# A change to a kernel

A Trainium2 kernel in raw Bass. Each change is traced through the code before it is run; then its result is given, and at the end why.

## The inputs

From the reference program:

~~~python
D_MODEL = 1024
BATCH = 1
SEQ = 1024
DEPTH = 1
GRID_W = 64
CTX_LEN = 256
D_MIX = D_MODEL
D_MLSTM = D_MIX // 2
D_CONV = D_MIX - D_MLSTM
M_HEADS = 4
V_DIM = D_MLSTM // M_HEADS
QK_DIM = V_DIM // 2
D_QK = M_HEADS * QK_DIM
N_GATES = 4 * M_HEADS
CHUNK = 128
CONV_WIDTH = 31
N_EXPERTS = 64
TOP_K = 8
D_EXPERT = D_MODEL // 4
D_SHARED = D_EXPERT
ROUTE_SCALE = 2.5
EXPERT_BLOCK = 128
EPS = 1e-6
IN_SPLITS = (D_QK, 2 * D_QK, 2 * D_QK + D_MLSTM, 2 * D_QK + 2 * D_MLSTM,
             2 * D_QK + 2 * D_MLSTM + N_GATES, 2 * D_QK + 2 * D_MLSTM + N_GATES + D_CONV)
D_IN = 2 * D_QK + 2 * D_MLSTM + N_GATES + 2 * D_CONV
CHUNK_2 = 64
LEFT_CHUNKS = 8
BAND = LEFT_CHUNKS + 1
ATTN_HEADS = 8
HEAD_DIM = 64
D_ATTN = ATTN_HEADS * HEAD_DIM
MAX_REL = 256
REL_FUTURE = CHUNK_2 - 1
N_REL = REL_FUTURE + MAX_REL + 1
D_SSM = D_MODEL // 2
SSM_GROUP = 16
SSM_GROUPS = D_SSM // SSM_GROUP
SSM_STATE = 64
STEP_MIN = 0.001
STEP_MAX = 0.1
N_BRANCH = 2
N_GROUPS = 4
TOP_K_2 = 2
def setup_inputs(seed=0):
    out = dict(first_inputs(seed))
    for name, value in second_inputs(seed + 1).items():
        if name != "x":
            out[name + "_2"] = value
    return out
def setup_inputs(seed=0):
    import zlib
    import numpy as np
    out = dict(_drawn_inputs(seed))
    spreads = {}
    factors = {'conv_ln_b': 2.819,
     'mix_norm_gain_2': 3.657,
     'b_gate_2': 8.0,
     'q_gain_2': 8.0,
     'k_gain_2': 5.985,
     'rel_bias_2': 5.44,
     'ssm_lambda_re_2': 64.0,
     'ssm_log_step_2': 18.887,
     'ssm_b_re_2': 31.728,
     'ssm_b_im_2': 24.624,
     'ssm_c_re_2': 28.848,
     'ssm_c_im_2': 24.952,
     'b_glu_2': 23.275,
     'group_bias_2': 46.705,
     'expert_bias_2': 33.413,
     'ssm_lambda_im_2': 6.289,
     'ffn_norm_gain_2': 4.721}
    for name, (base, spread) in spreads.items():
        noise = np.random.default_rng([zlib.crc32(name.encode()), seed]).standard_normal(out[name].shape)
        drawn = base * np.exp(spread * noise) if base else spread * noise
        out[name] = jnp.asarray(drawn.astype(out[name].dtype))
    for name, factor in factors.items():
        out[name] = (out[name] * factor).astype(out[name].dtype)
    return out
~~~

## The kernel

This version passes the check below. Parts that the changes do not touch are left out, as marked.

~~~python
import math
from contextlib import ExitStack
import concourse.bass as bass
from concourse import mybir
F32 = mybir.dt.float32
F32R = mybir.dt.float32r
I32 = mybir.dt.int32
ACT = mybir.ActivationFunctionType
ALU = mybir.AluOpType
AX_X = mybir.AxisListType.X
P = 128
D = 1024
KD = D // P
T = 1024
NT = T // P
# ... lines 16 to 35 left out
class Chain:
    def __init__(self, nc, name):
        self.sem, self.n = nc.alloc_semaphore(name), 0
    def then(self, ins):
        self.n += 1
        return ins.then_inc(self.sem, 1)
    def wait(self, eng):
        eng.wait_ge(self.sem, self.n)
    def link(self, eng, ins):
        self.then(ins)
        self.wait(eng)
# ... lines 47 to 50 left out
    s.nc, s.A, s.out = nc, A, out
    sb = lambda name, shape, dt=F32: nc.alloc_sbuf_tensor(name, shape, dt)
    s.psum = nc.alloc_psum_tensor("psum", [P, 8 * 512], F32)
    s.bank = [s.psum[:, i * 512:(i + 1) * 512] for i in range(8)]
    s.ident = sb("ident", [P, P])
    s.ones = sb("ones", [P, P])
# ... lines 57 to 80 left out
def sem(s, name):
    s.sems.append(s.nc.alloc_semaphore(name))
    return s.sems[-1]
# ... lines 84 to 87 left out
def here(s):
# ... lines 89 to 91 left out
class Opening:
    def __init__(self, s):
# ... lines 94 to 103 left out
        self.landed = [sem(s, f"norm_landed{i}") for i in range(n)]
# ... lines 105 to 114 left out
        return self.s.x[:, i, :] if i < NT else self.s.ctx_tok[:, i - NT, :]
    def piece(self, i):
        return slice(32 * i, 32 * i + 2)
# ... lines 118 to 128 stand in the diff
        sp.wait_ge(self.ada_done, 1)
        for t in range(NC):
            sp.dma_start(s.ctx_tok[:, t, :], A["ctx"][0, t * P:(t + 1) * P, :]).then_inc(self.landed[NT + t], 16)
        s.mixer_weights.load(sp, 1, C_QK, "qk")
    def constants(self, pool):
        s, c = self.s, self.s.pool_c
        c.then(pool.memset(s.ident[:, :], 0.0))
        c.then(pool.memset(s.ones[:, :], 1.0))
        c.then(pool.memset(s.tri_le[:, :], 1.0))
        c.then(pool.memset(s.tri_ge[:, :], 1.0))
        c.wait(pool)
        pool.affine_select(out=s.ident[:, :], in_=s.ident[:, :], compare_op=ALU.not_equal, fill=1.0,
                           base=0, pattern=[[-1, P]], channel_multiplier=1).then_inc(self.consts_set, 1)
        pool.affine_select(out=s.tri_le[:, :], in_=s.tri_le[:, :], compare_op=ALU.is_ge, fill=0.0,
                           base=0, pattern=[[1, P]], channel_multiplier=-1).then_inc(self.consts_set, 1)
        pool.affine_select(out=s.tri_ge[:, :], in_=s.tri_ge[:, :], compare_op=ALU.is_ge, fill=0.0,
                           base=0, pattern=[[-1, P]], channel_multiplier=1).then_inc(self.consts_set, 1)
# ... lines 146 to 198 left out
    def squares_act(self, act, part):
        for i in self.PARTS[part][1::2]:
            act.wait_ge(self.landed[i], 16)
            if i >= 2:
                act.wait_ge(self.summed_a, i // 2)
            act.activation(self.sq[:, 0, :], self.tile(i), ACT.Square, accum_out=self.ss[:, i:i + 1]).then_inc(self.summed_a, 1)
    def squares_dve(self, dve, part):
        for i in self.PARTS[part][0::2]:
            dve.wait_ge(self.landed[i], 16)
            if i >= 2:
                dve.wait_ge(self.summed_v, i // 2)
            dve.scalar_tensor_tensor(self.sq[:, 1, :], self.tile(i), 1.0, self.tile(i), ALU.mult, ALU.mult,
                                     accum_out=self.ss[:, i:i + 1]).then_inc(self.summed_v, 1)
    def columns(self, ap, part):
        return ap[:, self.PARTS[part].start:self.PARTS[part].stop]
    def inverse(self, dve, part):
        half = self.PARTS[part].stop // 2
        dve.wait_ge(self.summed_a, half)
        dve.wait_ge(self.summed_v, half)
        ss = self.columns(self.ss, part)
        self.s.dve_c.link(dve, dve.tensor_scalar(ss, ss, 1.0 / D, EPS, ALU.mult, ALU.add))
        dve.reciprocal(ss, ss).then_inc(self.inverted, 1)
    def root(self, act, part):
        act.wait_ge(self.inverted, part + 1)
        act.activation(self.columns(self.rs, part), self.columns(self.ss, part), ACT.Sqrt).then_inc(self.rooted, 1)
    def scale_dve(self, dve, part):
        dve.wait_ge(self.rooted, part + 1)
        for i in self.PARTS[part][0::2]:
            dve.tensor_scalar(self.tile(i), self.tile(i), self.rs[:, i:i + 1], None, ALU.mult).then_inc(self.scaled_v, 1)
    def scale_act(self, act, part):
        act.wait_ge(self.rooted, part + 1)
        for i in self.PARTS[part][1::2]:
            act.activation(self.tile(i), self.tile(i), ACT.Copy, scale=self.rs[:, i:i + 1]).then_inc(self.scaled_a, 1)
    def scalar_first(self, act):
        s, A, v1, v2 = self.s, self.s.A, self.v1, self.v2
# ... lines 234 to 250 left out
        for r, n in ((16, "q_gain_2"), (17, "k_gain_2")):
            for h in range(2):
                vec(v2[r:r + 1, h * 64:h * 64 + 64], A[n])
# ... lines 254 to 266 stand in the diff
        self.scale_act(act, 1)
    def vector_first(self, dve):
        s, c = self.s, self.s.dve_c
        dve.wait_ge(self.consts_set, 3)
        dve.wait_ge(self.vecs_turned, 1)
# ... lines 272 to 282 stand in the diff
            to = split(s.mod[:, i])
            got = s.bank[1][:, 32:64].rearrange("p (m i h j) -> p i h m j", i=2, h=2, j=2)[:, i]
            column = lambda v: split(s.vec[:, v:v + KD].rearrange("p (m o) -> p m o", o=1).to_broadcast([P, KD, 2]))
# ... lines 286 to 293 stand in the diff
        self.scale_dve(dve, 1)
class LaterSections:
    TILES, KH = 8, KD // 2
    def __init__(self, s, at, slots, products, part, gain_row):
        self.s, self.at, self.slots, self.products, self.part, self.gain_row = s, at, slots, products, part, gain_row
# ... lines 299 to 302 left out
    def load(self, pool):
        A, s = self.s.A, self.s
        src = A["w_ada"][0].rearrange("(h k p) n -> h p k n", p=P, h=2)
        for h in range(2):
            c0 = (2 + 3 * h) * D
            pool.dma_start(s.gpost[:, h, :], A["b_ada"][0:1, c0:c0 + D].to_broadcast([P, D])).then_inc(self.rows_in, 16)
        n_gain = 0
        for q in range(2 * self.TILES):
# ... lines 311 to 318 left out
            if kh == 0 and (2 + j // 2) % 3 == 2:
# ... lines 320 to 322 left out
                pool.dma_start(self.gain_row[:, j % 2, :], A[name][0:1, (j % 2) * 512:(j % 2) * 512 + 512].to_broadcast([P, 512])).then_inc(self.gain_in[j % 2], 16)
# ... lines 324 to 326 left out
    def multiply(self, act, q):
# ... lines 328 to 337 left out
        act.sem_inc(self.ada_used, 1)
    def add(self, pool, q):
        j, kh = divmod(q, 2)
        to = self.part[:, j % 2, :]
        if kh == 0 and j >= 2:
            pool.wait_ge(self.tile_done, self.at[j - 2] + 1)
        for k in range(self.KH):
            n = self.KH * q + k
            pool.wait_ge(self.product_ready, n + 1)
            if kh == 0 and k == 0:
                pool.tensor_copy(to, self.products[:, n % 2, :]).then_inc(self.added, 1)
            else:
                pool.wait_ge(self.added, n)
                pool.tensor_tensor(to, to, self.products[:, n % 2, :], ALU.add).then_inc(self.added, 1)
# ... lines 352 to 359 left out
    def finish(self, dve, j, bank):
# ... lines 361 to 369 left out
        else:
            col = lambda v: s.vec[:, v + 4 * half:v + 4 * half + 4]
# ... lines 372 to 375 left out
        dve.sem_inc(self.finished, 1)
def project_plan():
    gab = lambda m, between=(): [("gb", m, 0), ("ga", m, 0), *between, ("gb", m, 1), ("ga", m, 1)]
    last = [entry for i, part in enumerate((("gb", 3, 0), ("ga", 3, 0), ("gb", 3, 1), ("ga", 3, 1))) for entry in (part, ("gate", i, 0))]
# ... lines 380 to 389 left out
def stage_project(s):
    nc, A = s.nc, s.A
    plan = project_plan()
    by_act = ("kt", "gb", "turn_a")
    place = []
# ... lines 395 to 397 left out
        place.append(count[kind in by_act])
# ... lines 399 to 404 left out
    with nc.sbuf_tensor("b_gt", [P, 2, N_GT], F32) as b_gt:
        weights, ring, w_ready = s.mixer_weights, s.mixer_weights.ring, s.mixer_weights.ready
# ... lines 407 to 414 left out
        with nc.Block() as block, nc.sbuf_tensor("w_gt", [P, KD, N_GT], F32) as w_gt, \
                nc.sbuf_tensor("ada_part", [P, 2, 512], F32) as part, \
# ... lines 417 to 657 left out
        c.link(act, act.activation(AB, AB, ACT.Exp, scale=-1.0))
# ... lines 659 to 686 left out
        of = lambda i: bank[:, i * P:i * P + NCOL].rearrange("p (j d h) -> p j d h", j=STEPS, d=2)
# ... lines 688 to 721 left out
    def load(self, sp, slot, c0, name, to=0, n=512):
# ... lines 723 to 734 left out
    sb = lambda name, shape: s.mixer.enter_context(nc.sbuf_tensor(name, shape, F32))
# ... lines 736 to 742 left out
    s.E, s.EM, s.MX, s.EI, s.EN, s.WS, s.EA = (sb(n, [P, STEPS, 2, H1]) for n in ("E", "EM", "MX", "EI", "EN", "WS", "EA"))
# ... lines 744 to 747 left out
    s.lists = MaximaLists(s)
# ... lines 749 to 754 left out
        sb = lambda name, shape: s.mixer.enter_context(s.nc.sbuf_tensor(name, shape, F32))
# ... lines 756 to 775 left out
        R = lambda ap: ap.bitcast(F32R)
# ... lines 777 to 818 left out
        sb = lambda n, shape: stack.enter_context(nc.sbuf_tensor(n, shape, F32))
# ... lines 820 to 822 left out
        R = lambda ap: ap.bitcast(F32R)
# ... lines 824 to 970 left out
                def weights(v):
                    k = pairs[P0 + v][2]
                    dve.wait_ge(exp_ready, 2 * (v + 1))
                    dve.wait_ge(scores_done, v + 1)
                    if v >= 2:
                        dve.wait_ge(num_done, v - 1)
                    dve.tensor_tensor(pt[:, v % 2, :, :], both(0)[:, :, 0:P], decay[:, v // 2 % 2, 2 * k:2 * k + 2, :],
                                      ALU.mult).then_inc(pt_ready, 1)
# ... lines 979 to 1081 left out
        place = lambda n, shape, to: nc.alloc_sbuf_tensor_at(f"{name}_{n}", shape, F32, offset=to)
# ... lines 1083 to 1090 left out
        self.landed = [nc.alloc_semaphore(f"{name}_w_in{i}") for i in range(early)] + [None] * (KD // 2 - early)
        self.first_cut, self.first_ready = nc.alloc_semaphore(f"{name}_first_cut"), nc.alloc_semaphore(f"{name}_first_ready")
    R = staticmethod(lambda ap: ap.bitcast(F32R))
# ... lines 1094 to 1117 left out
class OutNorm:
    LAG = 2
    def __init__(self, s, name, stack, src_T, src_low, weights, x_src, gain, shift, rows_to, keep, router, src_high=None, post=None, bias_src=None, y=None):
        self.s, self.src_T, self.src_low, self.weights, self.x_src = s, src_T, src_low, weights, x_src
        self.columns = (gain, shift) if shift else (gain,)
        self.shift, self.rows_to, self.keep, self.router, self.bias_src = shift, rows_to, keep, router, bias_src
        nc = s.nc
        sb = lambda n, shape, dt=F32: stack.enter_context(nc.sbuf_tensor(f"{name}_{n}", shape, dt))
# ... lines 1126 to 1159 left out
    R = staticmethod(lambda ap: ap.bitcast(F32R))
# ... lines 1161 to 1190 left out
        for part in range(3):
# ... lines 1192 to 1198 left out
        R = self.R
# ... lines 1200 to 1286 left out
        s, R = self.s, self.R
# ... lines 1288 to 1302 left out
        def root(sums, inverted, rooted, t):
            act.wait_ge(inverted, t + 1)
            act.activation(sums[:, t:t + 1], sums[:, t:t + 1], ACT.Sqrt).then_inc(rooted, 1)
# ... lines 1306 to 1360 left out
    def add(self, eng, t):
        if t < 2:
            eng.wait_ge(self.x_in, 16 * NT)
        eng.wait_ge(self.y_scaled, t + 1)
        x = self.s.x[:, t, :]
        eng.tensor_tensor(x, x, self.y[:, t % self.SLOTS, :], ALU.add).then_inc(self.added[t % 2], 1)
# ... lines 1367 to 1383 left out
    def inverse(self, dve, sums, summed, inverted, t):
        one = sums[:, t:t + 1]
        dve.wait_ge(summed, t + 1)
        self.s.dve_c.link(dve, dve.tensor_scalar(one, one, 1.0 / D, EPS, ALU.mult, ALU.add))
        dve.reciprocal(one, one).then_inc(inverted, 1)
# ... lines 1389 to 1465 left out
class Moe:
    def __init__(self, s, name, E, K, F, direct, acc=None, second=None):
        self.name, self.E, self.K, self.F = name, E, K, F
        self.NB = T * K // P + E
# ... lines 1470 to 1504 left out
        self.ig_set, self.ig_seen = sem(s, f"{name}_ig_set"), sem(s, f"{name}_ig_seen")
# ... lines 1506 to 1516 left out
        for part in (self.GATE, self.UP):
# ... lines 1518 to 1522 left out
    def cut_low(self, dve, e, r, i):
        part = (self.GATE, self.UP, self.DOWN)[i]
        at = r * 6144 + part.start
        hi = self.high_down[:, r * 2048:(r + 1) * 2048] if i == 2 else self.high[:, (r % 2) * 4096 + part.start:(r % 2) * 4096 + part.stop]
        if i == 2:
            dve.wait_ge(self.w_high_down, e + 1)
        else:
            dve.wait_ge(self.w_high, 2 * e + i + 1)
        dve.tensor_tensor(self.low[:, at:at + 2048].bitcast(F32R), self.raw[r][:, part], hi, ALU.subtract).then_inc(self.w_low, 1)
# ... lines 1532 to 1534 left out
    def place(self, dve, g, turns):
# ... lines 1536 to 1540 left out
    def place_first(self, dve):
        dve.wait_ge(self.gathered[0], 16)
        dve.tensor_copy(self.xg[:, :], self.landing[:, 0:D]).then_inc(self.moved, 1)
# ... lines 1544 to 1551 left out
    def take_low(self, dve, g, i):
        dve.wait_ge(self.xh_ready, 2 * g + i + 1)
        k = slice(4 * i, 4 * i + 4)
        dve.tensor_tensor(self.xg_low[:, k, :].bitcast(F32R), self.bx[i].rearrange("p (k n) -> p k n", k=4), self.xg_high[:, k, :], ALU.subtract).then_inc(self.xl_ready, 1)
# ... lines 1556 to 1558 left out
        for part, src in zip((self.GATE, self.UP), self.sources):
# ... lines 1560 to 1566 left out
class FirstWeights:
# ... lines 1568 to 1571 left out
        self.s, self.x_src, self.landed, self.x_landed = s, x_src, [sem(s, f"w2_first_in{h}") for h in range(2)], sem(s, "x2_in")
        self.cut, self.split = sem(s, "w2_first_cut"), sem(s, "w2_first_split")
        self.sums_in = [s.nc.alloc_semaphore(f"sums_in{t}") for t in range(self.SUMS)]
    def place(self, at):
# ... lines 1576 to 1585 left out
    def cut_low(self, dve, h):
        dve.wait_ge(self.cut, h + 1)
        half = slice(4 * h, 4 * h + 4)
        dve.tensor_tensor(self.low[:, half, :].bitcast(F32R), self.raw[:, half, :], self.high[:, half, :], ALU.subtract).then_inc(self.split, 1)
# ... lines 1590 to 1602 left out
    def wait(self, sp):
        for h in range(2):
            sp.wait_ge(self.landed[h], 16)
        sp.wait_ge(self.x_landed, 16 * self.TILES)
class Router1:
# ... lines 1608 to 1612 left out
        self.s, self.mo, E = s, mo, mo.E
        flat = s.x[:, 0, :]
        self.gate, self.mask = (flat[:, i * NT * E:(i + 1) * NT * E].rearrange("p (t e) -> p t e", e=E) for i in range(2))
        self.w_in, self.logits_done, self.scored = sem(s, "r_w_in"), sem(s, "r_logits_done"), sem(s, "r_scored")
        self.shared = Shared(s, mo)
    def hold(self, stack):
        E = self.mo.E
        sb = lambda n, shape: stack.enter_context(self.s.nc.sbuf_tensor(n, shape, F32))
# ... lines 1621 to 1624 left out
    def load(self, sp):
        A = self.s.A
        sp.dma_start(self.w[:, :, :], A["w_router"][0].rearrange("(p k) e -> p k e", p=P)).then_inc(self.w_in, 16)
        sp.dma_start(self.b[:, :], A["b_router"][0:1, :].to_broadcast([P, self.mo.E])).then_inc(self.w_in, 16)
# ... lines 1629 to 1644 left out
        s, E = self.s, self.mo.E
# ... lines 1646 to 1653 left out
        s, E, H = self.s, self.mo.E, self.HALF
# ... lines 1655 to 1661 left out
    def choose(self, dve, t):
        c = self.s.dve_c
        c.link(dve, dve.tensor_tensor(self.biased[:, t, :], self.score[:, t, :], self.b[:, :], ALU.add))
        c.link(dve, dve.max(self.top[:, t, :], self.biased[:, t, :]))
        c.then(dve.match_replace(out=self.rest[:, t, :], in_to_replace=self.top[:, t, :], in_values=self.biased[:, t, :], imm_value=NEG))
# ... lines 1667 to 1673 left out
    def finish(self, dve):
# ... lines 1675 to 1678 left out
        c.wait(dve)
# ... lines 1680 to 1685 left out
        c.wait(dve)
def dispatch_programs(s, mo, gate, mask, start, idx, row_w, side=None):
    nc = s.nc
    E, K, NB, name = mo.E, mo.K, mo.NB, mo.name
    TL, ND = mo.listed, mo.direct
    ROUND = 12582912.0
    TC = 16 // K
    R, CHUNKS = TC * K, ND // TC
    F = lambda ap: ap.bitcast(F32R)
    with ExitStack() as stack:
        sb = lambda n, shape, dt=F32: stack.enter_context(nc.sbuf_tensor(f"{name}_{n}", shape, dt))
        key, blocks, before = sb("key", [P, NT, E]), sb("blocks", [P, E]), sb("before", [P, NT + 1, E])
        ends, base, keys = sb("ends", [P, E + 1]), sb("base", [P, E]), sb("keys", [P, NT, 8])
        tok_i, col_i = sb("tok_i", [P, NT], I32), sb("col_i", [P, P], I32)
        tok, col = sb("tok", [P, NT]), sb("col", [P, P])
        place, of_block = sb("place", [P, R]), sb("of_block", [P, R])
# ... lines 1702 to 1707 stand in the diff
            keys_ready, empty_ready, table_set, scattered, read_back = (
                sem(s, f"{name}_{x}") for x in ("keys_ready", "empty_ready", "table_set", "scattered", "read_back"))
        ranks_done, direct_ready, direct_used, turned, iotas, idx_set, blank = (
            sem(s, f"{name}_{x}") for x in ("ranks_done", "direct_ready", "direct_used", "tab_turned", "iotas", "idx_set", "blank"))
        lists = s.bank[0][:, 0:3 * NB]
        def gpsimd(pool):
            pool.iota(tok_i[:, :], pattern=[[P, NT]], base=0, channel_multiplier=1).then_inc(iotas, 1)
            pool.iota(col_i[:, :], pattern=[[1, P]], base=0, channel_multiplier=0).then_inc(iotas, 1)
            if TL:
                pool.iota(empty_i[:, :], pattern=[[0, P]], base=T, channel_multiplier=0).then_inc(iotas, 1)
                pool.wait_ge(table_set, 16)
                for t in range(TL):
                    pool.wait_ge(keys_ready, t + 1)
                    for k in range(K):
                        pool.indirect_dma_start(mo.table, bass.IndirectOffsetOnAxis(ap=dest[:, t, k:k + 1], axis=0),
                                                pair[:, t, k, :], None, bounds_check=NB * P - 1).then_inc(scattered, 16)
            pool.wait_ge(idx_set, 1)
# ... lines 1725 to 1728 left out
        def sync(sp):
            if TL:
                sp.wait_ge(empty_ready, 1)
                sp.dma_start(mo.table.rearrange("(b s) c -> b (s c)", s=P),
                             empty[0:NB, :, :].rearrange("b s c -> b (s c)")).then_inc(table_set, 16)
            for e in range(2):
                mo.load(sp, e, e)
            if side:
                side.store(sp, 0, NT // 2)
            if TL:
                sp.wait_ge(scattered, 16 * TL * K)
                sp.dma_start(back[0:NB, :, :].rearrange("b s c -> b (s c)"),
                             mo.table.rearrange("(b s) c -> b (s c)", s=P)).then_inc(read_back, 16)
            if side:
                side.store(sp, NT // 2, NT)
            sp.wait_ge(mo.moved, 1)
            for e in (2, 3):
                mo.load(sp, e, e)
        def tensor(pe):
            def add(q):
                pe.wait_ge(direct_ready, q + 1)
                for j in range(R):
                    last = pe.matmul(lists, F(here[:, j, :]), F(value[:, j, :, :].rearrange("p c b -> p (c b)")),
# ... lines 1752 to 1758 stand in the diff
                    if i == 3:
                        add(0)
# ... lines 1761 to 1767 stand in the diff
                side.down(pe, side.HALF, side.EARLY)
            if TL:
                pe.wait_ge(read_back, 16)
                for n, c in enumerate((0, 2)):
                    last = pe.matmul(lists[:, n * NB:(n + 1) * NB], back[0:NB, :, c], s.ident[0:NB, 0:NB], start=False, stop=(n == 1))
                last.then_inc(turned, 1)
            if side:
                side.down(pe, side.EARLY, 2 * NT - 2)
# ... lines 1776 to 1779 left out
        def scalar(act):
# ... lines 1781 to 1784 left out
            if side:
                side.scalar(act)
                for i in range(side.HALF):
                    side.move_act(act, i)
                act.wait_ge(direct_ready, CHUNKS)
            mo.cut_high(act, 0, 0)
            mo.cut_high_down(act, 0, 0)
            if not side:
                mo.cut_high(act, 1, 0)
            mo.cut_high_down(act, 1, 0)
            if side:
                for i in range(side.EARLY, 2 * NT - 2):
# ... lines 1797 to 1802 stand in the diff
        def vector(dve):
            c = s.dve_c
            over_k = lambda x: x.rearrange("p t (o e) -> p t o e", o=1).to_broadcast([P, TC, K, E])
            along = lambda x, n: x.rearrange("p (j o) -> p j o", o=1).to_broadcast([P, R, n])
            columns = lambda n: col[:, 0:n].rearrange("p (o n) -> p o n", o=1).to_broadcast([P, R, n])
            by_tile = found[:, :, :].rearrange("p (t k) e -> p t k e", k=K)
            def direct(q):
                tiles = slice(TL + q * TC, TL + (q + 1) * TC)
                for t in range(tiles.start, tiles.stop):
                    c.then(dve.max(keys[:, t, :], key[:, t, :]))
                c.wait(dve)
# ... lines 1814 to 1825 left out
                if q:
                    dve.wait_ge(direct_used, q)
# ... lines 1828 to 1831 left out
                c.wait(dve)
                dve.tensor_tensor(F(here[:, :, :]), columns(P), along(place[:, :], P), ALU.is_equal).then_inc(direct_ready, 1)
            dve.wait_ge(iotas, 3 if TL else 2)
            if TL:
                c.then(dve.memset(empty[:, :, 0], float(T)))
                c.then(dve.memset(empty[:, :, 2], 0.0))
                for part in range(2):
                    for k in range(K):
                        c.then(dve.tensor_copy(pair[:, :, k, part], tok_i[:, 0:TL]))
                c.wait(dve)
# ... lines 1842 to 1862 stand in the diff
                c.then(dve.tensor_scalar(dest[:, t, :], keys[:, t, 0:K], -1.0, None, ALU.add))
                for k in range(K):
                    c.link(dve, dve.scalar_tensor_tensor(hit[:, :], key[:, t, :], keys[:, t, k:k + 1], gate[:, t, :],
                                                         ALU.is_equal, ALU.mult, accum_out=pair[:, t, k, 2:3]))
# ... lines 1867 to 1872 stand in the diff
                    side.multiply(dve, 2 + q)
            if side:
                for i in range(side.HALF, side.EARLY):
                    side.move(dve, i)
                mo.cut_low(dve, 0, 0, 0)
                dve.wait_ge(turned, 1)
            else:
                mo.cut_low(dve, 0, 0, 0)
                dve.wait_ge(direct_used, CHUNKS)
# ... lines 1882 to 1886 left out
            dve.sem_inc(idx_set, 1)
            c.then(dve.tensor_tensor(row_w[:, 2:NB + 2], lists[:, 2 * NB:3 * NB], row_w[:, 2:NB + 2], ALU.add))
            c.wait(dve)
            dve.wait_ge(mo.ig_set, 2)
# ... lines 1891 to 1897 left out
def expert_programs(s, mo, start, idx, row_w):
    nc = s.nc
    E, F, NB, name = mo.E, mo.F, mo.NB, mo.name
    KF = F // P
    R = lambda ap: ap.bitcast(F32R)
    with ExitStack() as stack:
        sb = lambda n, shape, dt=F32: stack.enter_context(nc.sbuf_tensor(f"{name}_{n}", shape, dt))
# ... lines 1905 to 1938 left out
        def sync(sp):
# ... lines 1940 to 1946 left out
            if mo.follow:
# ... lines 1948 to 1953 left out
                mo.follow.wait(sp)
# ... lines 1955 to 1958 left out
        def gpsimd(pool):
            def free_y(q, n):
                if n is not None:
                    pool.wait_ge(added[q], 16 * n)
                pool.sem_inc(y_free, 1)
# ... lines 1964 to 2122 left out
def stage_mixture(s, mo, gate, mask, start, idx, row_w, side=None):
    with ExitStack() as routing:
        if side:
            side.hold(routing)
        lists = dispatch_programs(s, mo, gate, mask, start, idx, row_w, side)
    blocks = expert_programs(s, mo, start, idx, row_w)
# ... lines 2129 to 2149 left out
class Shared:
# ... lines 2151 to 2154 left out
        self.s, self.mo = s, mo
# ... lines 2156 to 2166 left out
        A = self.s.A
# ... lines 2168 to 2222 left out
    def place(self, i):
# ... lines 2224 to 2227 left out
        to, bank = self.place(i)
# ... lines 2229 to 2234 left out
        to, bank = self.place(i)
# ... lines 2236 to 2238 left out
def ffn1(s):
    nc, A = s.nc, s.A
    mo = Moe(s, "moe1", E1, TOP1, F1, 4, second=s.second_sum)
    gain, shift = (lambda k: s.mod[:, 3, k, 0:1]), (lambda k: s.mod[:, 2, k, 0:1])
    x_kept = nc.dram_tensor("x1_kept", (T, D), F32, kind="Internal").ap()
    mo.follow = s.first_weights = FirstWeights(s, x_kept)
    router = Router1(s, mo)
    mo.first_rows = router.shared
    stage_out(s, "out_1", router, src_T=s.hT, src_low=s.hT_cut, weights=s.out_weights, x_src=A["x"][0], gain=gain, shift=shift, rows_to=mo.rows,
              keep=x_kept, post=0, bias_src=A["b_out"][0:1, :])
    with ExitStack() as tables:
        tab = lambda name, shape, dt: tables.enter_context(nc.sbuf_tensor(name, shape, dt))
        start = tab("start1", [P, mo.E + 1], I32)
        idx = tab("idx1", [P, mo.NB + 5], I32)
        row_w = tab("row_w1", [P, mo.NB + 2], F32)
# ... lines 2254 to 2272 left out
ROUND = 12582912.0
# ... lines 2274 to 2307 left out
        sb = lambda name, shape: stack.enter_context(s.nc.sbuf_tensor(name, shape, F32))
# ... lines 2309 to 2334 left out
    def add(self, dve, o, a, b):
        self.s.dve_c.link(dve, dve.tensor_tensor(o, a, b, ALU.add))
# ... lines 2337 to 2355 left out
        part = lambda i, g, n: tmp[:, i, 0:g * n].rearrange("p (g n) -> p g n", g=g)
# ... lines 2357 to 2375 left out
        A = self.s.A
# ... lines 2377 to 2380 left out
        A = self.s.A
# ... lines 2382 to 2433 left out
        for part in TWO_PI:
# ... lines 2435 to 2484 left out
class BlockEntry:
    Y = 4
    def __init__(self, s, stack, acc, keep, qk_T, qk_at, v_tok, wide_at, ssm, bias):
# ... lines 2488 to 2493 left out
        self.ring = stack.enter_context(nc.sbuf_tensor("w2_ring", [P, 2, KD, 512], F32))
# ... lines 2495 to 2509 left out
        self.sums = stack.enter_context(nc.sbuf_tensor("entry_sums", [P, 2, NT], F32))
# ... lines 2511 to 2524 left out
    R = staticmethod(lambda ap: ap.bitcast(F32R))
# ... lines 2526 to 2535 left out
        s, A = self.s, self.s.A
# ... lines 2537 to 2577 left out
        s, R = self.s, self.R
# ... lines 2579 to 2627 left out
    def add(self, eng, t):
        if t >= FirstWeights.TILES:
            eng.wait_ge(self.x_in[t], 16)
        eng.wait_ge(self.y_scaled, t + 1)
        x = self.s.x[:, t, :]
        eng.tensor_tensor(x, x, self.slot(t), ALU.add).then_inc(self.added, 1)
# ... lines 2634 to 2646 left out
        s, R, sums = self.s, self.R, self.sums
# ... lines 2648 to 2654 left out
        def root(which, t, inverted, rooted):
            act.wait_ge(inverted, t + 1)
            one = sums[:, which, t:t + 1]
            act.activation(one, one, ACT.Sqrt).then_inc(rooted, 1)
# ... lines 2659 to 2714 left out
        s, R, sums, ssm = self.s, self.R, self.sums, self.ssm
        c = s.dve_c
        def inverse(which, t, summed, inverted):
            one = sums[:, which, t:t + 1]
            dve.wait_ge(summed, t + 2 - which)
            c.link(dve, dve.tensor_scalar(one, one, 1.0 / D, EPS, ALU.mult, ALU.add))
            dve.reciprocal(one, one).then_inc(inverted, 1)
# ... lines 2722 to 2857 left out
        sb = lambda name, shape: stack.enter_context(s.nc.sbuf_tensor(name, shape, F32))
# ... lines 2859 to 3040 left out
        sb = lambda name, shape: ctx.enter_context(nc.sbuf_tensor(name, shape, F32))
# ... lines 3042 to 3054 left out
    nc, A = s.nc, s.A
    q = t["parameters"]
    V, EC, ES, PW, BB = q.V, q.EC, q.ES, q.PW, q.BB
    WT, TM, MG, R, SP, U, UT = (t[n] for n in ("WT", "TM", "MG", "R", "SP", "U", "UT"))
# ... lines 3059 to 3068 left out
    part = ((room[0], spare[0], room[2], spare[1]), room)
# ... lines 3070 to 3371 left out
        sb = lambda name, shape: ctx.enter_context(nc.sbuf_tensor(name, shape, F32))
        t = {"WT": sb("ssm_WT", [P, 2 * GG, P]), "TM": sb("ssm_TM", [P, GRP, P]), "MG": sb("ssm_MG", [P, GG, NCH]),
             "SP": sb("ssm_SP", [P, 2, GG, NCH]), "U": sb("ssm_U", [P, GRP * P]), "UT": sb("ssm_UT", [P, GRP, P]),
             "parameters": parameters}
        t["R"] = sb("ssm_R", [P, 2, 2, GG // 2, NCH])
        stage_ssm(s, t, yT, br)
class Branches:
    HALF = T // 2
    def __init__(self, s, yaT, yaT_at, ysT, at):
        nc, A = s.nc, s.A
# ... lines 3382 to 3384 left out
        place = lambda name, shape, skip: nc.alloc_sbuf_tensor_at(name, shape, F32, offset=at + skip)
# ... lines 3386 to 3397 left out
    nc, A, HALF = s.nc, s.A, Branches.HALF
    UNITS = 2 * KD
    R = lambda ap: ap.bitcast(F32R)
# ... lines 3401 to 3544 left out
class Router2:
# ... lines 3546 to 3549 left out
        self.s, self.mo, self.gate, self.mask, self.gain = s, mo, gate, mask, gain
# ... lines 3551 to 3554 left out
        sb = lambda n, shape: stack.enter_context(self.s.nc.sbuf_tensor(n, shape, F32))
# ... lines 3556 to 3560 left out
    def load(self, sp):
        A, w, b, NL, w_in = self.s.A, self.w, self.b, self.NL, self.w_in
        sp.dma_start(w[:, :, 0:NG2], A["w_group_router_2"][0].rearrange("(k p) e -> p k e", p=P)).then_inc(w_in, 16)
        sp.dma_start(w[:, :, NG2:NL], A["w_expert_router_2"][0].rearrange("(k p) e -> p k e", p=P)).then_inc(w_in, 16)
        sp.dma_start(b[:, 0:NG2], A["group_bias_2"].to_broadcast([P, NG2])).then_inc(w_in, 16)
        sp.dma_start(b[:, NG2:NL], A["expert_bias_2"].to_broadcast([P, E2])).then_inc(w_in, 16)
# ... lines 3567 to 3570 left out
    def place(self, t):
# ... lines 3572 to 3600 left out
    def choose(self, dve, first, end, last):
        s, NL, n = self.s, self.NL, end - first
        tiles = slice(first, end)
        lg, pg, rest, top, find, gm, eg, off, el, gate, mask = (
            x[:, tiles, :] for x in (self.lg, self.pg, self.rest, self.top, self.find, self.gm, self.eg, self.off, self.el, self.gate, self.mask))
        c = s.dve_c
        L = lambda ins: c.link(dve, ins)
        dve.wait_ge(self.logits_done, end)
        for t in range(first, end):
            dve.wait_ge(self.out.x_rooted, t + 1)
            L(dve.scalar_tensor_tensor(self.lg[:, t, :], self.place(t), self.out.sums[:, t:t + 1], self.b[:, :], ALU.mult, ALU.add))
        if first == 0:
            dve.sem_inc(self.first_taken, 1)
        L(dve.tensor_copy(pg[:, :, 0:NG2], lg[:, :, 0:NG2]))
        for t in range(first, end):
            L(dve.max(self.top[:, t, :], self.pg[:, t, :]))
        L(dve.tensor_copy(find[:, :, 0:1], top[:, :, 0:1]))
        for t in range(first, end):
            L(dve.match_replace(out=self.rest[:, t, :], in_to_replace=self.find[:, t, :], in_values=self.pg[:, t, :], imm_value=BIG))
        L(dve.tensor_tensor(gm, rest[:, :, 0:NG2], pg[:, :, 0:NG2], ALU.not_equal))
        L(dve.tensor_tensor(eg, lg[:, :, 0:NG2], top[:, :, 0:1].to_broadcast([P, n, NG2]), ALU.subtract))
        if last:
            dve.sem_inc(self.to_exp, 1)
        L(dve.tensor_scalar(off, gm, -1.0, BIG, ALU.add, ALU.mult))
        spread = lambda x: x.rearrange("p t (g o) -> p t g o", o=1).to_broadcast([P, n, NG2, EPG])
        grouped = el.rearrange("p t (g e) -> p t g e", g=NG2)
        L(dve.tensor_tensor(grouped, lg[:, :, NG2:NL].rearrange("p t (g e) -> p t g e", g=NG2), spread(gm), ALU.mult))
        L(dve.tensor_tensor(grouped, grouped, spread(off), ALU.add))
        for t in range(first, end):
            L(dve.max(self.top[:, t, :], self.el[:, t, :]))
        L(dve.tensor_copy(find[:, :, 0:TOP2], top[:, :, 0:TOP2]))
        for t in range(first, end):
            L(dve.match_replace(out=self.rest[:, t, :], in_to_replace=self.find[:, t, :], in_values=self.el[:, t, :], imm_value=BIG))
        L(dve.tensor_tensor(mask, rest, el, ALU.not_equal))
        L(dve.tensor_tensor(mask.rearrange("p t (g e) -> p (t g) e", g=NG2), mask.rearrange("p t (g e) -> p (t g) e", g=NG2),
                            gm.rearrange("p t (g o) -> p (t g) o", o=1).to_broadcast([P, n * NG2, EPG]), ALU.mult))
        L(dve.tensor_tensor(gate, el, top[:, :, 0:1].to_broadcast([P, n, E2]), ALU.subtract))
# ... lines 3638 to 3647 stand in the diff
        L(dve.tensor_reduce(sums[:, 1, :], eg[:, :, :], AX_X, ALU.add))
        L(dve.tensor_tensor(sums[:, 2, :], sums[:, 0, :], sums[:, 1, :], ALU.mult))
        L(dve.reciprocal(sums[:, 0, :], sums[:, 2, :]))
        L(dve.tensor_tensor(gate[:, :, :], gate[:, :, :], one(sums[:, 0, :], E2), ALU.mult))
def ffn2(s, merged, yaT, mT, mT_cut, x_kept):
# ... lines 3653 to 3656 left out
    gate, mask = (s.gpost[:, 0, i * NT * E2:(i + 1) * NT * E2].rearrange("p (t e) -> p t e", t=NT) for i in range(2))
# ... lines 3658 to 3660 left out
    with ExitStack() as tables:
        tab = lambda name, shape, dt: tables.enter_context(nc.sbuf_tensor(name, shape, dt))
        start = tab("start2", [P, mo.E + 1], I32)
        idx = tab("idx2", [P, mo.NB + 5], I32)
        row_w = tab("row_w2", [P, mo.NB + 2], F32)
# ... lines 3666 to 3711 left out
~~~

## The check

Each version is built for the chip and then run in the instruction-level simulator with its race detector on. The run must end, and the outputs must be finite and agree with the reference within bounds. A version can fail by a data race, a semaphore race, a deadlock, NaN or inf, wrong values, a read of memory that it has not written, or a refusal by the build. The simulator fills memory that was never written with NaN and refuses most reads of bytes that still belong to an earlier tile. The race detector takes semaphore waits and drains, with what follows from them, as order. Queue order serves between TensorE's matmuls and transposes, except in the row-tile case below; on another engine it does not order a compute instruction's write after an earlier compute instruction's read, whatever the distance. It also counts as data races, when nothing orders them, two engines on one PSUM bank and 32-partition quadrant, reads included; two matmuls from different row tiles of one tiling mode into one bank and quadrant; and two Pool instructions in which different Q7 cores both read or both write the same 16 partitions, the cores being counted from each operand's start partition. A wait on an engine's compute instruction covers its earlier compute instructions. Most reads of SBUF or PSUM bytes last written under another tensor's name are refused, padding included.

## Change 1, to the kernel above

~~~diff
--- before.py
+++ after.py
@@ -118,11 +118,11 @@
     def sync_first(self, sp):
         s, A = self.s, self.s.A
         w_src = A["w_ada"][0].rearrange("(k p) (s n) -> s p k n", p=P, n=D)
+        for t in range(NT // 2):
+            sp.dma_start(s.x[:, t, :], A["x"][0, t * P:(t + 1) * P, :]).then_inc(self.landed[t], 16)
         for k in range(0, KD, 2):
             for i in range(2):
                 sp.dma_start(self.wada[:, i, k:k + 2], w_src[i][:, k:k + 2]).then_inc(self.wada_in[k // 2], 16)
-        for t in range(NT // 2):
-            sp.dma_start(s.x[:, t, :], A["x"][0, t * P:(t + 1) * P, :]).then_inc(self.landed[t], 16)
         s.mixer_weights.load_gates(sp, 0)
         for t in range(NT // 2, NT):
             sp.dma_start(s.x[:, t, :], A["x"][0, t * P:(t + 1) * P, :]).then_inc(self.landed[t], 16)
@@ -254,13 +254,13 @@
         vec(self.v3[:, :], A["conv_w"][0].rearrange("w (m p) -> (w m) p", p=P))
         act.wait_ge(self.consts_set, 1)
         act.activation(self.rs[:, 0:1], s.ident[:, 0:1], ACT.Sqrt)
+        self.squares_act(act, 0)
+        self.root(act, 0)
+        self.scale_act(act, 0)
         act.wait_ge(self.rows_set, 1)
         act.wait_ge(self.ada_done, 1)
         for i in range(2, 4):
             act.activation(self.rows[self.piece(i), :], s.bank[2 + i][self.piece(i), :], ACT.Copy).then_inc(self.rows_moved, 1)
-        self.squares_act(act, 0)
-        self.root(act, 0)
-        self.scale_act(act, 0)
     def scalar_later(self, act):
         self.squares_act(act, 1)
         self.root(act, 1)
@@ -272,11 +272,13 @@
         c.then(dve.tensor_copy(s.vec[:, :], s.bank[0][:, 0:P]))
         c.then(dve.tensor_copy(s.convw[:, :], s.bank[0][:, 256:256 + TAPS * KC]))
         c.link(dve, dve.tensor_copy(s.vec2[:, :], s.bank[0][:, 128:146]))
+        self.squares_dve(dve, 0)
+        self.inverse(dve, 0)
+        self.scale_dve(dve, 0)
         dve.wait_ge(self.rows_set, 1)
         dve.wait_ge(self.ada_done, 1)
         for i in range(2):
             dve.tensor_copy(self.rows[self.piece(i), :], s.bank[2 + i][self.piece(i), :]).then_inc(self.rows_moved, 1)
-        self.squares_dve(dve, 0)
         dve.wait_ge(self.ada_turned, 1)
         split = lambda ap: ap.rearrange("p (h m) j -> p h m j", h=2)
         for i in range(2):
@@ -286,8 +288,6 @@
             c.link(dve, dve.tensor_tensor(to, got, column(8 * i), ALU.add))
         last = dve.scalar_tensor_tensor(to, to, 1.0, column(VEC["g_pre_mix"]), ALU.add, ALU.mult)
         last.then_inc(self.mod_set, 1)
-        self.inverse(dve, 0)
-        self.scale_dve(dve, 0)
     def vector_later(self, dve):
         self.squares_dve(dve, 1)
         self.inverse(dve, 1)
@@ -1702,6 +1702,9 @@
         weight, weight_high, weight_low = sb("weight", [P, R]), sb("weight_high", [P, R]), sb("weight_low", [P, R])
         found, value = sb("found", [P, R, E]), sb("value", [P, R, 3, NB])
         here, in_block = sb("here", [P, R, P]), sb("in_block", [P, R, NB])
+        within, upto = sb("within", [P, E * NT]), sb("upto", [P, E * NT])
+        QUARTERS = 4
+        numbers_done, weights_set = sem(s, f"{name}_numbers_done"), sem(s, f"{name}_weights_set")
         if TL:
             dest, pair, hit = sb("dest", [P, TL, K], I32), sb("pair", [P, TL, K, 3]), sb("hit", [P, E])
             empty_i, empty, back = sb("empty_i", [P, P], I32), sb("empty", [P, P, 3]), sb("back", [P, P, 3])
@@ -1752,7 +1755,7 @@
                                      start=(q == 0 and j == 0), stop=(q == CHUNKS - 1 and j == R - 1 and not TL))
                 last.then_inc(direct_used, 1)
             pe.matmul(s.bank[0][:, 0:NT * E], s.tri_le[:, :], mask[:, :, :].rearrange("p t e -> p (t e)"), start=True, stop=True)
-            pe.matmul(s.bank[1][:, 0:NT * E], s.ones[:, :], mask[:, :, :].rearrange("p t e -> p (t e)"), start=True, stop=True).then_inc(ranks_done, 1)
+            pe.matmul(s.bank[1][:, 0:NT * E].rearrange("p (e t) -> p e t", t=NT), s.ones[:, :], mask[:, :, :].rearrange("p t e -> p e t"), start=True, stop=True).then_inc(ranks_done, 1)
             if side:
                 for i in range(1, 4):
                     side.gate_up(pe, i, 0)
@@ -1761,7 +1764,16 @@
                     side.gate_up(pe, i, 1)
                 side.down(pe, 0, side.HALF)
             else:
-                add(0)
+                for j in range(R):
+                    if j % (R // QUARTERS) == 0:
+                        pe.wait_ge(direct_ready, j // (R // QUARTERS) + 1)
+                    last = pe.matmul(lists[:, 0:NB], F(here[:, j, :]), F(value[:, j, 0, :]), start=(j == 0), stop=(j == R - 1))
+                last.then_inc(numbers_done, 1)
+                pe.wait_ge(direct_ready, QUARTERS + 1)
+                for j in range(R):
+                    last = pe.matmul(s.bank[1][:, 0:2 * NB], F(here[:, j, :]), F(value[:, j, 1:3, :].rearrange("p c b -> p (c b)")),
+                                     start=(j == 0), stop=(j == R - 1))
+                last.then_inc(direct_used, 1)
             for q in range(1, CHUNKS):
                 add(q)
             if side:
@@ -1797,6 +1809,8 @@
                     side.move_act(act, i)
             for i in range(2):
                 mo.take_high(act, 0, i)
+            if not side:
+                act.wait_ge(weights_set, 1)
             if side:
                 for i in range(2 * NT - 2, 2 * NT):
                     side.move_act(act, i)
@@ -1842,21 +1856,27 @@
                 dve.tensor_copy(empty[:, :, 1], empty_i[:, :]).then_inc(empty_ready, 1)
             c.then(dve.tensor_scalar(tok[:, :], tok_i[:, :], -float(T), None, ALU.add))
             c.then(dve.tensor_copy(col[:, :], col_i[:, :]))
+            c.link(dve, dve.memset(within[:, :], 1.0))
+            c.then(dve.memset(within.rearrange("p (e t) -> p e t", t=NT)[:, :, 0:1], 0.0))
+            c.then(dve.memset(ends[:, 0:1], 0.0))
+            if not side:
+                c.then(dve.memset(idx[:, 0:2], T))
+                c.then(dve.memset(idx[:, NB + 2:NB + 5], T))
+                c.then(dve.memset(row_w[:, 0:2], 0.0))
+                s.route_finish(dve)
+            c.wait(dve)
             dve.wait_ge(ranks_done, 1)
-            c.then(dve.memset(ends[:, 0:1], 0.0))
-            c.then(dve.memset(blocks[:, :], 1.0))
-            c.then(dve.memset(before[:, 0, :], 0.0))
-            c.link(dve, dve.tensor_copy(before[:, 1:NT + 1, :], s.bank[1][:, 0:NT * E].rearrange("p (t e) -> p t e", t=NT)))
-            for t in range(2, NT + 1):
-                c.link(dve, dve.tensor_tensor(before[:, t, :], before[:, t, :], before[:, t - 1, :], ALU.add))
-            for j in range(1, NT):
-                c.link(dve, dve.scalar_tensor_tensor(blocks[:, :], before[:, NT, :], float(j * P), blocks[:, :], ALU.is_gt, ALU.add))
+            c.link(dve, dve.tensor_tensor_scan(upto[:, :], within[:, :], s.bank[1][:, 0:NT * E], 0.0, ALU.mult, ALU.add))
+            c.link(dve, dve.tensor_scalar(blocks[:, :], upto.rearrange("p (e t) -> p t e", t=NT)[:, NT - 1, :], (P - 1) / 2.0, 1.0 / P, ALU.add, ALU.mult))
+            c.link(dve, dve.tensor_scalar(blocks[:, :], blocks[:, :], ROUND, None, ALU.add))
+            c.link(dve, dve.tensor_scalar(blocks[:, :], blocks[:, :], -ROUND, 1.0, ALU.add, ALU.max))
             c.link(dve, dve.tensor_tensor_scan(ends[:, 1:E + 1], s.ones[:, 0:E], blocks[:, :], 0.0, ALU.mult, ALU.add))
             c.then(dve.tensor_copy(start[:, :], ends[:, :]))
             c.link(dve, dve.tensor_scalar(base[:, :], ends[:, 0:E], float(P), None, ALU.mult))
             all_tiles = [P, NT, E]
-            c.link(dve, dve.tensor_tensor(before[:, 0:NT, :], before[:, 0:NT, :], base[:, :].rearrange("p (o e) -> p o e", o=1).to_broadcast(all_tiles), ALU.add))
+            c.link(dve, dve.tensor_tensor(before[:, 0:NT, :], upto.rearrange("p (e t) -> p t e", t=NT), base[:, :].rearrange("p (o e) -> p o e", o=1).to_broadcast(all_tiles), ALU.add))
             c.link(dve, dve.tensor_tensor(key[:, :, :], s.bank[0][:, 0:NT * E].rearrange("p (t e) -> p t e", t=NT), before[:, 0:NT, :], ALU.add))
+            c.link(dve, dve.tensor_tensor(key[:, :, :], key[:, :, :], s.bank[1][:, 0:NT * E].rearrange("p (e t) -> p t e", t=NT), ALU.subtract))
             c.link(dve, dve.tensor_tensor(key[:, :, :], key[:, :, :], mask[:, :, :], ALU.mult))
             for t in range(TL):
                 c.link(dve, dve.max(keys[:, t, :], key[:, t, :]))
@@ -1867,6 +1887,51 @@
                 dve.sem_inc(keys_ready, 1)
                 if t % 2 == 1:
                     side.multiply(dve, t // 2)
+            def numbers():
+                for t in range(NT):
+                    c.then(dve.max(keys[:, t, :], key[:, t, :]))
+                c.wait(dve)
+                c.link(dve, dve.tensor_scalar(place[:, :].rearrange("p (t k) -> p t k", k=K), keys[:, :, 0:K], -1.0, None, ALU.add))
+                c.link(dve, dve.tensor_scalar(of_block[:, :], place[:, :], -63.5, 1.0 / P, ALU.add, ALU.mult))
+                c.link(dve, dve.tensor_scalar(of_block[:, :], of_block[:, :], ROUND, None, ALU.add))
+                c.link(dve, dve.tensor_scalar(of_block[:, :], of_block[:, :], -ROUND, None, ALU.add))
+                c.then(dve.scalar_tensor_tensor(place[:, :], of_block[:, :], -float(P), place[:, :], ALU.mult, ALU.add))
+                c.link(dve, dve.tensor_tensor(in_block[:, :, :], columns(NB), along(of_block[:, :], NB), ALU.is_equal))
+                c.link(dve, dve.tensor_tensor(F(value[:, :, 0, :].rearrange("p (t k) b -> p t k b", k=K)), in_block[:, :, :].rearrange("p (t k) b -> p t k b", k=K),
+                                              tok[:, :].rearrange("p (t o u) -> p t o u", o=1, u=1).to_broadcast([P, TC, K, NB]), ALU.mult))
+                n = R // QUARTERS
+                for q in range(QUARTERS):
+                    part = slice(q * n, (q + 1) * n)
+                    dve.tensor_tensor(F(here[:, part, :]), col[:, :].rearrange("p (o n) -> p o n", o=1).to_broadcast([P, n, P]),
+                                      place[:, part].rearrange("p (j o) -> p j o", o=1).to_broadcast([P, n, P]), ALU.is_equal).then_inc(direct_ready, 1)
+            def weights():
+                c.link(dve, dve.tensor_tensor(by_tile, over_k(key[:, :, :]), keys[:, :, 0:K].rearrange("p t (k o) -> p t k o", o=1).to_broadcast([P, TC, K, E]),
+                                              ALU.is_equal))
+                c.link(dve, dve.tensor_tensor(by_tile, by_tile, over_k(gate[:, :, :]), ALU.mult))
+                c.link(dve, dve.tensor_reduce(weight[:, :], found[:, :, :], AX_X, ALU.add))
+                c.link(dve, dve.tensor_copy(F(weight_high[:, :]), weight[:, :]))
+                c.link(dve, dve.tensor_tensor(weight_low[:, :], weight[:, :], weight_high[:, :], ALU.subtract))
+                c.then(dve.tensor_tensor(F(value[:, :, 1, :]), in_block[:, :, :], along(weight_high[:, :], NB), ALU.mult))
+                c.link(dve, dve.tensor_tensor(F(value[:, :, 2, :]), in_block[:, :, :], along(weight_low[:, :], NB), ALU.mult))
+                dve.sem_inc(direct_ready, 1)
+            if not side:
+                numbers()
+                dve.wait_ge(numbers_done, 1)
+                c.link(dve, dve.tensor_scalar(idx[:, 2:NB + 2], lists[:, 0:NB], float(T), None, ALU.add))
+                dve.sem_inc(idx_set, 1)
+                weights()
+                dve.wait_ge(mo.ig_set, 2)
+                mo.cut_low(dve, 0, 0, 0)
+                mo.place_first(dve)
+                mo.cut_low(dve, 0, 0, 1)
+                for i in range(2):
+                    mo.take_low(dve, 0, i)
+                dve.wait_ge(direct_used, 1)
+                c.link(dve, dve.tensor_copy(row_w[:, 2:NB + 2], s.bank[1][:, 0:NB]))
+                c.then(dve.tensor_tensor(row_w[:, 2:NB + 2], s.bank[1][:, NB:2 * NB], row_w[:, 2:NB + 2], ALU.add))
+                c.wait(dve)
+                dve.sem_inc(weights_set, 1)
+                return
             for q in range(CHUNKS):
                 direct(q)
                 if side:
@@ -3638,10 +3703,13 @@
         if last:
             dve.sem_inc(self.to_exp, 1)
     def finish(self, dve):
+        s = self.s
+        self.choose(dve, NT - 2, NT, True)
+        s.route_finish = self.shares
+    def shares(self, dve):
         s, gate, mask, eg, sums = self.s, self.gate, self.mask, self.eg, self.sums
         one = lambda x, n: x.rearrange("p (t o) -> p t o", o=1).to_broadcast([P, NT, n])
         L = lambda ins: s.dve_c.link(dve, ins)
-        self.choose(dve, NT - 2, NT, True)
         dve.wait_ge(self.exped, 2)
         L(dve.tensor_tensor(gate[:, :, :], gate[:, :, :], mask[:, :, :], ALU.mult))
         L(dve.tensor_reduce(sums[:, 0, :], gate[:, :, :], AX_X, ALU.add))
~~~

### Trace

1. The hunks in diff order.
- `sync_first`: the loads of x tiles 0..3 move ahead of the `wada` loads. Touches `landed[0..3]`, `wada_in`.
- `scalar_first`: `squares_act/root/scale_act(0)` move ahead of the `rows` moves. Touches `sq[:,0]`, `ss`, `rs`, banks 4 and 5.
- `vector_first`: `squares_dve/inverse/scale_dve(0)` move ahead of the `rows` moves. Touches `sq[:,1]`, `ss`, `dve_c`.
- `dispatch_programs` allocations: `within`, `upto` [P, E*NT], `numbers_done`, `weights_set`.
- `tensor`: counts go to bank 1 in (e t) order. The no-`side` path uses `lists[:,0:NB]` in bank 0, then bank 1 `[0:2*NB]`.
- `scalar`: a wait on `weights_set`.
- `vector`: a segmented scan, a rounded block count, and `numbers`, `weights` and an early return.
- `Router2`: `finish` splits, and `shares` runs later through `s.route_finish`.

2. `sync_first`. Each `landed[t]` belongs to one DMA, so a count of 16 is complete in any order. The printed lines keep the same DMAs and totals. Closed.

3. `scalar_first` and `vector_first`: can the new order cycle? ACT runs its squares on tiles 1 and 3, waiting `landed[i]` and, for tile 3, `summed_a` at `i // 2` (1). `root` waits `inverted` 1. DVE does tiles 0 and 2, then `inverse` waits both sums at `half`. With tiles 0..3 as part 0, that is 2. `scale_dve` waits `rooted` 1. ACT never waits on DVE before its squares end, so this part finishes.

The other feeds include `vecs_turned` for DVE and SP's loads. SP's printed wait on `ada_done` comes after tiles 4..7. The matmul program and `load_gates` are left out, so their waits cannot be read. The printed lines give no cycle.

4. Hazards of the same move. ACT writes `rs[:,0:1]` in the warm-up Sqrt, then `root` writes it again. Between them stands `inverted`, which follows `summed_a` at 2, and a wait on an instruction covers ACT's earlier ones. `scale_dve` overwrites tiles that `squares_dve` read, and `summed_v` was waited in `inverse`. On ACT, `root` passes `inverted`, which follows all its squares. `vec`, `convw` and `vec2` are covered by `c.link` before the squares. Closed.

5. Counts. The output `s.bank[1]...("p (e t) -> p e t")` pairs with the moving `mask ... "p t e -> p e t"`, so both are [P, E, NT]. Column e*8+t gets the tile count, 512 columns for 64 experts, which is one bank. The Trainium skill's page on PSUM says a non-contiguous pattern slows matmuls, not that it is illegal. The output itself is contiguous.

6. Scan. `within` is 1.0, linked, then 0 at every t=0, and `c.wait` stands before the scan. State = within*state + count, so `upto[e,0]` = count 0, `upto[e,1]` = their sum, and `upto[e,7]` = total, with a restart at each e. The scan takes one PSUM tensor input, and the skill allows at most one. The key is rank + `upto` + base − count, which equals rank + base + the exclusive sum, as before. Each of these instructions has at most one PSUM input.

7. Block count: (n+63.5)/128, rounded by 12582912. n=0 gives 0.496, so 0, lifted to 1 by max. n=1 gives 0.504, so 1. n=128 gives 1.496, so 1. n=129 gives 1.504, so 2. n=1024 gives 8.496, so 8. The removed loop gave the same values.

8. First mixture (`side` set): `idx`, `row_w` and `route_finish` are skipped. Bank 1 is now read up to the key subtraction, where before it was read only by one copy. Could `side.gate_up` write bank 1 sooner? Its bank choice is left out. `add(0)` and `multiply` come after the key on DVE. The 4 KiB growth cannot be totalled.

9. Second mixture, `numbers`. With K=2, TC=8 and R=16, `tok`'s [P,8] broadcast matches the 8 tiles. `keys` is complete before `place` through `c.wait`. n=4, and quarters 0, 1, 2, 3 raise `direct_ready` to 1, 2, 3, 4. PE waits j//4+1 at j=0, 4, 8, 12. `value[:,:,0]` is linked before the first quarter. Both matmul operands are written through `F`. Bank 0 is overwritten only after `direct_ready` 1, when the key has been read. Closed.

10. `weights`. PE waits `direct_ready` 5, which comes by `sem_inc` after the link on `value[:,:,2]`. All increments come from DVE in order. DVE writes `value` columns 1 and 2 only after `numbers_done`, when PE has read column 0. DVE reads bank 0 after `numbers_done`, and PE goes on to bank 1 only after `direct_ready` 5, which follows that read. `start=(j == 0)` opens one group per bank.

11. Does ACT's wait on `weights_set` deadlock? DVE's `take_low` needs `xh_ready`, and ACT's `take_high` precedes the wait. DVE then needs `direct_used`, which needs only `direct_ready` 5. `place_first` needs a gather, released by `idx_set` before `weights()`. Who raises `ig_set` is left out; the removed path also waited 2 there. No printed cycle.

12. Could PE overwrite bank 1 before DVE's `row_w` reads? DVE reads it after `take_low`, when PE may have entered the transposes or the first expert. No printed line makes PE wait for `weights_set`. A clash needs `bx` or an expert product to use bank 1, and those bank assignments are left out. This stays an open risk.

13. `row_w` and `idx`. `idx[:,0:2]`, `idx[:,NB+2:NB+5]` and `row_w[:,0:2]` are set early, and the middles after the sums. `tensor_copy` is linked before the add, and `c.wait` precedes `weights_set`. The whole `idx` is written before `idx_set`. Closed.

14. `shares`. `gate` and `mask` lie in `s.gpost`, and PE's ranks read only `mask`, finished in `choose`. `gate` is next read in `weights()`, after linked instructions. `eg` and `sums` come from a stack whose closing line is left out. If it closes early, a tensor of the dispatch written before `shares` could cover `eg`. The printed lines do not show that. `exped` reaches 2 in the earlier stage, and no printed line clears it.

15. Weighing. The arithmetic, counts and printed waits all close. Three places rest on unseen lines: the lifetime of `eg` and `sums`, bank 1 during the late `row_w` reads, and space. None is a shown fault. The riskiest new access is the bank 1 read into `row_w`, closed against its producer by `dve.wait_ge(direct_used, 1)`. The forecast is a pass, with moderate confidence.

Verdict before the run: it passes the check (chance of passing: 62 in 100).

### Result

The version failed with a data race.

~~~text
RaceCondition: Single-core race (core 0)
WRITE(moe2_raw2) without proper synchronization with prior op READ(moe2_value) which is PE instruction #9493, but this WRITE is only synchronized with PE instructions through #9492. The current op is SDMA packets on HWDGE queue of SP (qSPDynamicHW) engines 0,1,2,3,4,5,6,7,8,9,10,11,12,13,14,15 (#463 on engine 0).
Prior Instruction I-16136 :  PE Matmult wait:S[moe2_direct_ready]>=5 out=[dt.float32@psum_set+512:[[4096, 128], [1, 64]]] in=[dt.float32r@moe2_value_set+32:[[1536, 128], [1, 64]], dt.float32r@moe2_here_set:[[2048, 128], [1, 128]]] start_tensor_calc=True stop_tensor_calc=False tile_size=(128, 128) tile_position=(0, 0) 
Current Instruction I-15750 :  SP DMACopy wait:S[moe2_rows_moved]>=1 out=[dt.float32@moe2_raw2_set:[[6144, 128], [1, 2048]]] in=[dt.float32@in_w_e_gate_2_set+524288:[[2048, 128], [1, 2048]]] queue=qSPDynamicHW mode=Copy oob_is_err=True cce_op=AluOpType.bypass single_packet=False ant_dge_precooked=True  update:S[moe2_gu_in2]+=16
~~~

## Trying a fix

SP's load of moe2_raw2 waits only `moe2_rows_moved` >= 1, yet overwrites bytes of moe2_value that PE #9493 reads. That matmul waits `direct_ready` >= 5 and starts at value+32. As NB = 16 + 16 = 32, this is part 1, j = 0, of the new weights group into bank 1. SP is ordered only through #9492, the numbers group. `place_first` raises `moved`; the removed path waited `direct_used` before `idx_set`. The change's early return puts `place_first` first and `dve.wait_ge(direct_used, 1)` after `take_low`. `moved` must follow `direct_used`. A wait in `sync` would cover SP's loads, raw3 included; on DVE it also stands ahead of `xg` and the later low halves. Moving the `row_w` sums with it also ends the bank 1 reads before `moved` admits the row transposes.

~~~diff
--- before.py
+++ after.py
@@ -1923,8 +1923,4 @@
                 dve.wait_ge(mo.ig_set, 2)
                 mo.cut_low(dve, 0, 0, 0)
-                mo.place_first(dve)
-                mo.cut_low(dve, 0, 0, 1)
-                for i in range(2):
-                    mo.take_low(dve, 0, i)
                 dve.wait_ge(direct_used, 1)
                 c.link(dve, dve.tensor_copy(row_w[:, 2:NB + 2], s.bank[1][:, 0:NB]))
@@ -1932,4 +1928,8 @@
                 c.wait(dve)
                 dve.sem_inc(weights_set, 1)
+                mo.place_first(dve)
+                mo.cut_low(dve, 0, 0, 1)
+                for i in range(2):
+                    mo.take_low(dve, 0, i)
                 return
             for q in range(CHUNKS):
~~~

`moved` now follows `direct_used` >= 1, and that wait covers both PE groups, so SP's loads of raw2 and raw3 come after every read of `value` and `here`. `direct_used` needs only `direct_ready` 5, raised in `weights()`, so no new cycle appears. No count or space changes. The early `idx_set` still lets Pool run ahead of the weights group; a left-out Pool write over dispatch scratch, or a short life of `eg`, could show next. A pass is more likely. Chance of passing: 77 in 100.

The patched version passed the check.

The run confirms that `direct_used` before `place_first` cures the reported race without a deadlock; the patched version was not run on a chip. It adds more order than that race needs: placing the first rows now waits for the weights matmuls and `row_w` sums, giving up an overlap. For the reported bytes SP could wait for `direct_used` in `sync` instead. Moving the sums was not tested alone. The cover for `xg` and the low halves, and row transposes in bank 1, rest on left-out lines.

## Why change 1 failed

The deciding rule is in the Trainium skill's Architecture overview: engines run independently and are ordered only through semaphores. The DMA page adds that a DMA's wait stands on the issuing sequencer. What protected these bytes before was a chain through DVE, which waited for all the table matmuls before it raised `idx_set`; the gather that `place_first` waits for comes after that. A chip has the same missing order and can get wrong row weights; whether the timing strikes was not run.

The trace in hindsight. No step asked who waits on `moved`. Step 11 used `place_first` only to ask about deadlock: "`place_first` needs a gather, released by `idx_set` before `weights()`". The printed answer is `sp.wait_ge(mo.moved, 1)` before `mo.load(sp, e, e)` for experts 2 and 3. Experts 0 and 1 load with no such wait, which suggests that it guards memory still used by the dispatch.

Step 10 checked `value` only against DVE's writes, not against a DMA over the same bytes. Step 15 then counted three open places and missed this one, so its claim that the printed waits all close was false. Step 12's bank 1 worry was not what the message reported, and the patched version does not settle it, because it moves those reads ahead of `moved`.

Step 5's 512 columns hold for the first mixture; the second, with 32 blocks and hence 16 experts, has 128.

To carry over. When a change signals a result before a later reader has finished, list every wait on that signal and on those derived from it, DMA issuers in unchanged code included. Check whether each relied on it to free memory that the delayed reader still uses.
